# A change to a kernel

A Trainium2 kernel in raw Bass. Each change is traced through the code before it is run; then its result is given, and at the end why.

## The inputs

From the reference program:

~~~python
D_MODEL = 1024
BATCH = 1
SEQ = 512
DEPTH = 2
MIX_A = 512
MLSTM_HEADS = 4
MLSTM_DH = MIX_A // MLSTM_HEADS
MLSTM_CHUNK = 128
CONV_K = 4
MIX_B = D_MODEL - MIX_A
S5_GROUP = 16
S5_GROUPS = MIX_B // S5_GROUP
S5_STATE = 64
DT_MIN = 1e-3
DT_MAX = 1e-1
IN_A = 4 * MIX_A + 2 * MLSTM_HEADS + MIX_B
NSA_HEADS = 16
NSA_KV = 4
NSA_DH = D_MODEL // NSA_HEADS
KV_W = NSA_KV * NSA_DH
CMP_BLOCK = 32
CMP_STRIDE = 16
CMP_HIDDEN = 256
SEL_BLOCK = 64
SEL_TOPK = 16
WINDOW = 512
NSA_QBLOCK = 32
IN_C = D_MODEL + 6 * KV_W + 3 * NSA_HEADS
FORCE = 1e9
REL_BUCKETS = 32
REL_MAX_DIST = 128
MOE_GROUPS = 4
MOE_PER_GROUP = 4
MOE_EXPERTS = MOE_GROUPS * MOE_PER_GROUP
MOE_HIDDEN = 256
MOE_TOPK = 2
N_EVEN = (DEPTH + 1) // 2
N_ODD = DEPTH // 2
EPS = 1e-6
NEG = -1e30
kernel_name = 'hybrid_mlstm_s5_nsa_hmoe'
~~~

The reference program's inputs, by name, type and shape:

~~~text
x: float32 [1, 512, 1024]
c: float32 [1, 1024]
rel_bias: float32 [32, 16]
ada_w: float32 [2, 2, 1024, 3072]
ada_b: float32 [2, 2, 3072]
norm_g: float32 [2, 2, 1024]
final_g: float32 [1024]
a_w_in: float32 [1, 1024, 2568]
a_conv: float32 [1, 4, 1024]
a_b_i: float32 [1, 4]
a_b_f: float32 [1, 4]
a_head_g: float32 [1, 512]
s5_lam_re: float32 [1, 32, 64]
s5_lam_im: float32 [1, 32, 64]
s5_log_dt: float32 [1, 32]
s5_b_re: float32 [1, 32, 64, 16]
s5_b_im: float32 [1, 32, 64, 16]
s5_c_re: float32 [1, 32, 16, 64]
s5_c_im: float32 [1, 32, 16, 64]
s5_d: float32 [1, 32, 16]
s5_glu_w: float32 [1, 32, 16, 16]
s5_glu_b: float32 [1, 32, 16]
a_w_out: float32 [1, 1024, 1024]
n_w_in: float32 [1, 1024, 2608]
n_b_gate: float32 [1, 48]
n_cmp_pos: float32 [1, 2, 32, 64]
n_cmp_w1: float32 [1, 2, 2048, 256]
n_cmp_b1: float32 [1, 2, 256]
n_cmp_w2: float32 [1, 2, 256, 64]
n_cmp_b2: float32 [1, 2, 64]
n_w_out: float32 [1, 1024, 1024]
r_grp_w: float32 [2, 1024, 4]
r_grp_b: float32 [2, 4]
r_exp_w: float32 [2, 1024, 4, 4]
r_exp_b: float32 [2, 4, 4]
e_w_gate: float32 [2, 16, 1024, 256]
e_w_up: float32 [2, 16, 1024, 256]
e_w_down: float32 [2, 16, 256, 1024]
~~~

## The kernel

This version passes the check below. Parts that the changes do not touch are left out, as marked.

~~~python
from contextlib import ExitStack
import numpy as np
import concourse.bass as bass
from concourse import mybir
F32 = mybir.dt.float32
U32 = mybir.dt.uint32
ALU = mybir.AluOpType
ACT = mybir.ActivationFunctionType
AX = mybir.AxisListType
P = 128
T = 512
D = 1024
KD = D // P
# ... lines 14 to 16 left out
G5, S5P, S5C = 32, 64, 16
TAU = 8
NCH = T // TAU
NPW = TAU + 1
NH, NKV, R, DH = 16, 4, 4, 64
# ... lines 22 to 26 left out
EPS = 1e-6
# ... lines 28 to 33 left out
PB = 128
CC = 256
PI = float(np.pi)
C1 = 6.28125
# ... lines 38 to 45 stand in the diff
for _h in range(MH):
    STAGES += [("ml_h", 1 + NT + 2)] + [(f"ada1_{_h + 1}", 1)]
# ... lines 48 to 67 left out
for _n, (_, _i, _b) in enumerate(STEPS):
# ... lines 69 to 87 left out
def expert_chunks(l):
    out = []
# ... lines 90 to 96 stand in the diff
          + expert_chunks(0) + [("nin", 0, 0), ("nin", 0, 1)]
          + [x for c in range(8) for x in (("ada", 3, c), ("nin", 0, c + 2))]
# ... lines 99 to 101 left out
PLACE, LAST = {}, {}
# ... lines 103 to 122 left out
def dims(ap, *free, off=0):
    return bass.AP(tensor=ap.tensor, offset=ap.offset + off, ap=[list(ap.ap[0])] + [list(f) for f in free])
def build(nc, a, onehot, out):
# ... lines 126 to 128 left out
    with ExitStack() as ctx:
# ... lines 130 to 135 left out
        xT = sb("xT", [P, KD, T])
        hT = sb("hT", [P, KD, T])
        mixT = sb("mixT", [P, KD, T])
        arena = sb("arena", [P, 27136])
        ident = sb("ident", [P, P])
        ones = sb("ones", [P, P])
        par = sb("par", [P, 128 + 96])
        mod = sb("mod", [P, 4, 24])
        amul = sb("amul", [P, KD])
        sil = sb("sil", [P, KD])
        rstd = sb("rstd", [P, T])
        small = sb("small", [P, 96])
        def region(start, shape, parts=P, of=arena):
            n = int(np.prod(shape))
            ap = of[0:parts, start:start + n]
            if len(shape) == 1:
                return ap
            letters = "abcde"[:len(shape)]
            return ap.rearrange(f"p ({' '.join(letters)}) -> p {' '.join(letters)}",
                                **{x: s for x, s in zip(letters[1:], shape[1:])})
        Mt = region(0, [G5, P])
        ET = region(4096, [G5, P])
        Vaug = region(4096, [NT, MH, 129])
        F9 = region(8192, [G5, NPW, S5C])
        twc = region(12800, [G5, NCH])
        tws = region(14848, [G5, NCH])
        hmx = region(12800, [NT, MH, P])
        uk = region(16896, [G5, TAU, S5C])
        uk2 = region(16896, [TAU, MA], parts=NCH)
        Gk = region(16896, [G5, P], parts=16)
        ea = region(16896, [G5, NCH])
        za = region(18944, [G5, NCH])
# ... lines 168 to 170 left out
        Ba = region(20992, [G5, S5C])
        Bb = region(21504, [G5, S5C])
        Ca = region(22016, [G5, S5C])
        Cb = region(22528, [G5, S5C])
        Bba = region(23040, [G5, S5C])
        Bbb = region(23552, [G5, S5C])
        pc = region(24064, [G5, NPW])
        ps = region(24352, [G5, NPW])
        pt = region(24640, [G5, NPW])
        crow = region(25088, [2, 4, P])
        lrow = region(26112, [2, P], parts=32)
        s5s = region(26368, [16, G5])
        Ea = region(0, [G5, TAU, S5C], of=mixT[:, :, :].rearrange("p a b -> p (a b)"))
        so = region(0, [NT, MA], of=mixT[:, :, :].rearrange("p a b -> p (a b)"))
        F9f = region(8192, [G5, NPW * S5C])
# ... lines 186 to 214 left out
        Pw = region(20488, [4, T])
# ... lines 216 to 221 stand in the diff
        w2k = region(24968, [2, P])
# ... lines 223 to 226 left out
        tab = region(6144, [NH], parts=33)
# ... lines 228 to 232 left out
        frs = region(4096, [1024], parts=NH)
        osb = region(8192, [NT, D])
        wif = sb("wif", [P, KD, 8])
        gluc = region(7184, [G5, S5C])
        blk = region(7696, [TAU])
        vecs = sb("vecs", [P, 8])
        d5 = sb("d5", [16, G5])
        glub = sb("glub", [P, G5])
# ... lines 241 to 244 left out
        ct1 = region(2 * (T + 3), [T], of=misc)
# ... lines 246 to 249 left out
        sgn = sb("sgn", [P, 1])
        tokn = sb("tokn", [P, NT])
        jj = sb("jj", [P, P])
# ... lines 253 to 255 left out
        wsem = [sem(f"chunk_in{i}") for i in range(NSLOT + NXS)]
# ... lines 257 to 263 stand in the diff
                 "qk_ready", "v_ready", "so_ready", "arg_ready", "dexp_ready", "w_ready", "hm_ready",
                 "mixh_ready", "mix_ready", "x_upd", "dve_chain", "act_chain", "pool_chain", "dbg_out",
# ... lines 266 to 271 left out
        S = {n: sem(n) for n in names}
        xg_in = [sem(f"xg_in{i}") for i in range(4)]
        def bank(stage, i=0):
            return banks[TILE[(stage, i)][0]]
        def wait_full(eng, stage, i=0):
            b, nth = TILE[(stage, i)]
            eng.wait_ge(full[b], nth + 1)
        def wait_bank(eng, stage, i=0):
            b, nth = TILE[(stage, i)]
            if nth:
                eng.wait_ge(free[b], nth)
        def wait_read(eng, stage, i=0):
            b, nth = TILE[(stage, i)]
            eng.wait_ge(free[b], nth + 1)
        def fsem(stage, i=0):
            return full[TILE[(stage, i)][0]]
        def rsem(stage, i=0):
            return free[TILE[(stage, i)][0]]
        block = ctx.enter_context(nc.Block())
        def chunk(kind, m, c):
            s = PLACE[(kind, m, c)][0]
            return ring[:, s, :, :] if s < NSLOT else xring[s - NSLOT]
        @block.sync
        def _(sp):
# ... lines 296 to 320 left out
            for kind, m, c in CHUNKS:
                s, count, former = PLACE[(kind, m, c)]
                if s >= NSLOT and (m, s) not in in_arena:
                    in_arena.add((m, s))
                    sp.wait_ge(S["x_upd"], KD * (2 * m + 1))
                if former:
                    k0, m0, c0 = former
                    if k0 == "cw":
                        sp.wait_ge(S["cw_used"], 2 * m0 + c0 + 1)
                    elif k0 == "ada" and m0 == 3:
                        sp.wait_ge(S["ada_sum"], 24 + c0 + 1)
                    elif k0 == "ada":
                        sp.wait_ge(ada_used, 12 * m0 + c0 + 1)
                    else:
                        wait_full(sp, *LAST_TILE[(k0, m0, c0)])
                dst = chunk(kind, m, c)
                w = src[kind](m, c)
                if kind == "ed":
                    dst = dst.rearrange("p k c -> p (k c)").rearrange("p (k c) -> p k c", c=D)
                w = w.rearrange("(p k) c -> p k c" if kind in ("eg", "eu") else "(k p) c -> p k c", p=P)
                sp.dma_start(dst, w).then_inc(wsem[s], 16)
            for t in range(NT):
                sp.wait_ge(S["out_ready"], 2 * t + 2)
                sp.dma_start(out[0, t * P:(t + 1) * P, :], osb[:, t, :]).then_inc(S["out_sem"], 16)
            sp.wait_ge(S["out_sem"], 16 * NT)
        def wait_chunk(eng, kind, m, c):
            s, count, _ = PLACE[(kind, m, c)]
            eng.wait_ge(wsem[s], 16 * count)
# ... lines 349 to 352 left out
        def _(pe):
            mm, tr = nc.tensor.matmul, nc.tensor.transpose
            pe.wait_ge(S["const_ready"], 1)
            pe.wait_ge(S["x_in"], 16 * NT)
# ... lines 357 to 361 left out
            wait_bank(pe, "param")
            pe.wait_ge(S["raw_in"], RAW_IN)
            b = bank("param")
            tr(b[:, 0:128], raw[:, 0, :], ident[:, :])
# ... lines 366 to 371 stand in the diff
                    last = tr(bank("ct", s)[:, t * P:(t + 1) * P], crow[:, s, t, :], ident[:, :])
                last.then_inc(fsem("ct", s), 1)
            for i in range(2):
                wait_bank(pe, "fvec", i)
                if i == 0:
# ... lines 377 to 428 stand in the diff
                    for t in range(NT):
# ... lines 430 to 434 left out
            def ch_proj(stage, kind, m, cs, first=0):
                for n, c in enumerate(cs):
                    wait_chunk(pe, kind, m, c)
                    for j in range(2):
                        i = first + 2 * n + j
                        wait_bank(pe, stage, i)
                        for k in range(KD):
                            last = mm(bank(stage, i)[:, :], chunk(kind, m, c)[:, k, j * P:(j + 1) * P], hT[:, k, :],
                                      start=(k == 0), stop=(k == KD - 1))
# ... lines 444 to 449 stand in the diff
                for q in range(4):
                    last = tr(bank("u2", i)[0:NCH, q * P:(q + 1) * P],
# ... lines 452 to 457 stand in the diff
                last = tr(bank("ut", g // 8)[:, (g % 8) * NCH:(g % 8 + 1) * NCH],
# ... lines 459 to 470 stand in the diff
                    wait_bank(pe, "s5_e1", g // 8)
                    pe.wait_ge(S["ug_ready"], 4)
                    pe.wait_ge(S["et_ready"], 8)
                last = mm(bank("s5_e1", g // 8)[:, (g % 8) * NCH:(g % 8 + 1) * NCH], ET[:, g, :], Ug[:, g, :],
                          start=True, stop=True)
                if g % 8 == 7:
                    last.then_inc(fsem("s5_e1", g // 8), 1)
            for i in range(4):
                wait_bank(pe, "s5_eb", i)
                pe.wait_ge(S["ea_ready"], i + 1)
                mm(bank("s5_eb", i)[:, :], perm[:, :], ea[:, 8 * i:8 * i + 8, :].rearrange("p a b -> p (a b)"),
                   start=True, stop=True).then_inc(fsem("s5_eb", i), 1)
# ... lines 483 to 511 left out
            for i in range(8):
                st, ii = ("s5_k", i) if i < 4 else ("s5_t", i - 4)
# ... lines 514 to 740 left out
            for n in range(NI + 3):
# ... lines 742 to 762 left out
                if n >= 3:
# ... lines 764 to 768 left out
                    if b == 0:
                        half = 128 * (hp % 2)
# ... lines 771 to 792 left out
        def _(act):
            AC = nc.scalar.activation
            cnt = [0]
            def link(ins):
                cnt[0] += 1
                ins.then_inc(S["act_chain"], 1)
                act.wait_ge(S["act_chain"], cnt[0])
# ... lines 800 to 807 left out
            act.wait_ge(S["const_ready"], 1)
            for s, r, ap in rows:
                d(raw[r:r + ap.shape[0], s, :], ap).then_inc(S["raw_in"], 16)
            for half in range(2):
# ... lines 812 to 860 stand in the diff
                AC(rstd[:, :], rstd[:, :], ACT.Sqrt).then_inc(S["sqrt_ready"], 1)
# ... lines 862 to 879 stand in the diff
            AC(grow[:, 2, :], grow[:, 2, :], ACT.Ln, bias=1.0).then_inc(S["act_gate"], 1)
            act.wait_ge(S["arg_ready"], 2)
            AC(grow[:, 1, :], grow[:, 1, :], ACT.Exp).then_inc(S["act_gate"], 1)
            def conv_tile(st, i, n):
                wait_full(act, st, i)
                if n >= 2:
                    act.wait_ge(S["conv_ready"], n - 1)
                AC(cpad[:, n % 2, 3:], bank(st, i)[:, :], ACT.Copy).then_inc(S["cpad_ready"], 1)
                act.wait_ge(S["cpad_ready"], n + 1)
                nc.scalar.nop().then_inc(rsem(st, i), 1)
            def conv_sig(n):
# ... lines 891 to 893 left out
                AC(ct1[:, :], qkT[:, n, :], ACT.Sigmoid).then_inc(S["sig_ready"], 1)
# ... lines 895 to 900 stand in the diff
                   ACT.Copy).then_inc(S["ea_ready"], 1)
                act.wait_ge(S["ea_ready"], i + 1)
                nc.scalar.nop().then_inc(rsem("s5_e1", i), 1)
            for n in range(4, 8):
                conv_tile("qk2", n - 4, n)
# ... lines 906 to 1079 left out
            for i in range(8):
                wait_full(act, "xo", i)
                AC(osb[:, i // 2, (i % 2) * T:(i % 2 + 1) * T], bank("xo", i)[:, :], ACT.Copy).then_inc(S["out_ready"], 1)
        @block.vector
        def _(dve):
            V = nc.vector
            cnt = [0]
            def link(ins):
                cnt[0] += 1
                ins.then_inc(S["dve_chain"], 1)
# ... lines 1090 to 1122 stand in the diff
                link(V.tensor_scalar(t, x, 1.0 / (2 * PI), MAGIC, ALU.mult, ALU.add))
                link(V.tensor_scalar(t, t, MAGIC, None, ALU.subtract))
                for part in (C1, C2, C3):
                    link(V.tensor_scalar(c, t, -part, None, ALU.mult))
                    link(V.tensor_tensor(x, x, c, ALU.add))
                link(V.tensor_scalar(x, x, 3.1415925, -3.1415925, ALU.min, ALU.max))
                link(V.tensor_scalar(c, x, -1.0, None, ALU.mult))
                link(V.tensor_tensor(c, x, c, ALU.max))
# ... lines 1131 to 1136 stand in the diff
            signal(S["dve_s5"])
            dve.wait_ge(S["act_s5"], 4)
# ... lines 1139 to 1155 left out
            link(V.tensor_tensor(t1, t1, t2, ALU.subtract))
# ... lines 1157 to 1168 stand in the diff
            bB = dims(Bbb[:, 0, :], [S5C, G5], [0, TAU], [1, S5C])
            t4 = Mt.rearrange("p g (t c) -> p g t c", t=TAU)
            link(V.tensor_tensor(Ea, pcr, bA, ALU.mult))
# ... lines 1172 to 1232 stand in the diff
            link(V.tensor_scalar(li, bank("gates", 0)[0:4, :], vecs[0:4, 0:1], None, ALU.add))
            signal(rsem("gates", 0))
            wait_full(dve, "gates", 1)
            link(V.tensor_scalar(lf, bank("gates", 1)[0:4, :], vecs[0:4, 1:2], None, ALU.add))
            signal(rsem("gates", 1))
# ... lines 1238 to 1243 stand in the diff
            link(V.tensor_tensor_scan(sc, nM, lf, 0.0, ALU.mult, ALU.add))
            link(V.tensor_tensor(A, li, sc, ALU.subtract))
# ... lines 1246 to 1270 left out
                link(V.tensor_tensor(f2(za[:, sl]), bank("s5_eb", i)[:, :], f2(tws[:, sl]), ALU.mult))
                signal(rsem("s5_eb", i))
# ... lines 1273 to 1291 left out
            dve.wait_ge(S["glu_in"], 16 * TAU)
            for i in range(4):
# ... lines 1294 to 1297 left out
                if i == 0:
                    ada_part(1, 0)
                wait_full(dve, "s5_glu", i)
# ... lines 1301 to 1307 stand in the diff
                sl = slice(8 * i, 8 * i + 8)
                link(V.tensor_tensor(f2(Ug[:, sl]), f2(za[:, sl]), f2(ea[:, sl]), ALU.mult))
                signal(S["ys_ready"])
            for i in range(8):
                st, ii = ("s5_k", i) if i < 4 else ("s5_t", i - 4)
                wait_full(dve, st, ii)
                link(V.tensor_copy(uk2[:, :, 64 * i:64 * i + 64].rearrange("p t (g c) -> p g t c", c=S5C),
                                   bank(st, ii)[0:NCH, :].rearrange("p (g t c) -> p g t c", t=TAU, c=S5C)))
                signal(rsem(st, ii))
# ... lines 1317 to 1655 left out
        def _(pool):
            G = nc.gpsimd
            cnt = [0]
            def link(ins):
                cnt[0] += 1
                ins.then_inc(S["pool_chain"], 1)
                pool.wait_ge(S["pool_chain"], cnt[0])
# ... lines 1663 to 1678 left out
            link(G.iota(tokn[:, :], pattern=[[P, NT]], base=-4096, channel_multiplier=1,
                        allow_small_or_imprecise_dtypes=True))
# ... lines 1681 to 1691 stand in the diff
            pool.wait_ge(S["st_ready"], 1)
# ... lines 1693 to 1700 left out
            pool.dma_start(headg[:, :], a["a_head_g"].rearrange("o g -> (o g)").partition_broadcast(P)).then_inc(S["headg_in"], 16)
# ... lines 1702 to 1747 left out
            pool.dma_start(b2v[:, :], a["n_cmp_b2"][0, 1].partition_broadcast(P)).then_inc(S["nsa_in"], 16)
            pool.dma_start(bng[:, :], a["n_b_gate"][0].partition_broadcast(P)).then_inc(S["nsa_in"], 16)
            pool.wait_ge(S["f_out"], 16)
            pool.wait_ge(S["x_upd"], 2 * KD)
            for p in range(0, P, REP):
                pool.dma_start(biasT[p:p + REP, :, :],
                               bass.AP(tensor=bias_d.tensor, offset=bias_d.offset + P - 1 - p,
                                       ap=[[1023, REP], [REP * 1024, NH], [1, T]])).then_inc(S["bias_in"], 16)
            ada_sums(3)
# ... lines 1757 to 1764 stand in the diff
    ratio = np.log(np.maximum(dist, 1).astype(np.float32) / np.float32(exact)) / np.float32(np.log(MAXD / exact))
# ... lines 1766 to 1768 left out
def kernel(**inputs):
# ... lines 1770 to 1778 left out
    onehot = nc.dram_tensor("in_onehot", [33, 1024], F32, kind="ExternalInput").ap()
# ... lines 1780 to 1783 left out
~~~

## The check

Each version is built for the chip and then run in the instruction-level simulator with its race detector on. The run must end, and the outputs must be finite and agree with the reference within bounds. A version can fail by a data race, a semaphore race, a deadlock, NaN or inf, wrong values, a read of memory that it has not written, or a refusal by the build. The simulator fills memory that was never written with NaN and refuses most reads of bytes that still belong to an earlier tile.

## Change 1, to the kernel above

~~~diff
--- before.py
+++ after.py
@@ -38,8 +38,9 @@
 C2 = float(np.float32(2 * np.pi - C1))
 C3 = float(2 * np.pi - C1 - C2)
 MAGIC = 12582912.0
-STAGES = [("x", KD), ("param", 1), ("ct", 2), ("fvec", 2), ("ada0", 1), ("s5_e", 8), ("s5_g", 8), ("norm0", 1),
-          ("u", 4), ("u2", 8), ("ut", 4), ("gates", 2), ("qk", 4), ("s5_e1", 4), ("s5_eb", 4), ("qk2", 4),
+STAGES = [("x", KD), ("param", 1), ("adap", 1), ("norm0", 1), ("adap", 1), ("ct", 2), ("fvec", 2), ("adap", 2), ("ada0", 1),
+          ("u", 4), ("adap", 2), ("ada0g", 1), ("gates", 2), ("s5_e", 8), ("u2", 8), ("s5_g", 8), ("ut", 4), ("qk", 4),
+          ("s5_e1", 4), ("s5_eb", 4), ("qk2", 4),
           ("s5_zb", 4), ("s5_y", 4), ("v", 8), ("ada1_0", 1), ("s5_glu", 4), ("o", 8), ("s5_k", 4), ("s5_t", 4),
           ("gcol", 1)]
 STAGES += [("ml_h", 4)]
@@ -90,7 +91,8 @@
     for e in range(NI2 + 1):
         out += [(w, l, e) for w in ("eg", "eu") if e < NI2] + [("ed", l, e - 1)] * (e > 0)
     return out
-CHUNKS = ([("ada", 0, c) for c in range(12)] + [("ain", 0, c) for c in (8, 9, 0, 1, 2, 3, 4, 5)]
+CHUNKS = ([("ada", 0, c) for c in range(8)] + [("ain", 0, 8), ("ain", 0, 9)] + [("ada", 0, c) for c in range(8, 12)]
+          + [("ain", 0, c) for c in (0, 1, 2, 3, 4, 5)]
           + [("ada", 1, 0), ("ada", 1, 1), ("ain", 0, 6), ("ain", 0, 7)] + [("ada", 1, c) for c in range(2, 12)]
           + [("aout", 0, 0), ("aout", 0, 1), ("ada", 2, 0), ("ada", 2, 1), ("aout", 0, 2), ("aout", 0, 3)]
           + [("ada", 2, c) for c in range(2, 12)]
@@ -216,6 +218,8 @@
         PTc = region(22536, [4, T])
         Pr = region(16384, [3, 2, T])
         PTr = region(19456, [3, 2, T])
+        arow = region(6160, [2, 2, CC])
+        silz = region(7184, [KD, 32])
         oh = region(5120, [1024], parts=33)
         chid = region(22536, [2, 2, NKV, 32])
         wng = region(24584, [KD, 48])
@@ -257,7 +261,7 @@
         ada_used = sem("ada_used")
         full = [sem(f"bank_full{i}") for i in range(8)]
         free = [sem(f"bank_free{i}") for i in range(8)]
-        names = ["x_in", "raw_in", "small_in", "const_ready", "x_ready", "par_ready", "sil_ready", "mod_ready",
+        names = ["x_in", "raw_in", "dt_in", "c_in", "small_in", "angle", "pool_s5", "twiddle", "rows_ready", "rows_used", "const_ready", "x_ready", "par_ready", "sil_ready", "mod_ready",
                  "pow_ready", "e_ready", "et_ready", "g_ready", "m_in", "sq_ready", "h_part", "h_ready",
                  "uk_ready", "ug_ready", "act_s5", "dve_s5", "ea_ready", "za_ready", "xs_ready", "y_ready",
                  "ys_ready", "glu_in", "glu_ready", "gates_ready", "gcol_ready", "cpad_ready", "conv_ready", "sig_ready",
@@ -366,6 +370,51 @@
             tr(b[:, 128:224], raw[0:96, 1, :], ident[0:96, 0:96])
             tr(b[:, 224:256], lrow[:, 0, :], ident[0:32, 0:32])
             tr(b[:, 256:288], lrow[:, 1, :], ident[0:32, 0:32]).then_inc(fsem("param"), 1)
+            def ada_rows(q):
+                wait_bank(pe, "adap", q)
+                pe.wait_ge(S["sil_ready"], 1)
+                b = bank("adap", q)
+                for c in (2 * q, 2 * q + 1):
+                    wait_chunk(pe, "ada", 0, c)
+                    o = CC * (c % 2)
+                    for k in range(KD):
+                        g = k % 4
+                        last = mm(b[32 * g:32 * g + 32, o:o + CC], silz[:, k, :], chunk("ada", 0, c)[:, k, :],
+                                  start=(k < 4), stop=(k >= 4), skip_group_check=True)
+                    last.then_inc(ada_used, 1)
+                nc.tensor.nop().then_inc(fsem("adap", q), 1)
+            def ada_columns(q, stage):
+                if q in (0, 4):
+                    wait_bank(pe, stage)
+                pe.wait_ge(S["rows_ready"], q + 1)
+                for j in range(4):
+                    last = mm(bank(stage)[:, 4 * q + j:4 * q + j + 1], arow[:, q % 2, j // 2, P * (j % 2):P * (j % 2) + P],
+                              ones[:, 0:1], start=True, stop=True)
+                last.then_inc(S["rows_used"], 1)
+            def ada(m, chunks, stage, i=0):
+                wait_bank(pe, stage, i)
+                pe.wait_ge(S["sil_ready"], 1)
+                for c in chunks:
+                    w = chunk("ada", m, c)
+                    pe.wait_ge(S["ada_sum"], 12 * (m - 1) + c + 1)
+                    for j in range(2):
+                        last = mm(bank(stage, i)[:, 2 * c + j:2 * c + j + 1], w[:, 0, j * P:(j + 1) * P],
+                                  ones[:, 0:1], start=True, stop=True)
+                    last.then_inc(ada_used, 1)
+                mm(bank(stage, i)[:, 32:33], ones[:, :], sil[:, 0:1], start=True, stop=True).then_inc(fsem(stage, i), 1)
+            def ada_part(m, q):
+                ada(m, (2 * q, 2 * q + 1), f"ada{m}_{q}")
+            def norm(m):
+                wait_bank(pe, f"norm{m}")
+                b = bank(f"norm{m}")
+                for k in range(KD):
+                    pe.wait_ge(S["sq_ready"], KD * m + k + 1)
+                    last = mm(b[:, :], ones[:, :], hT[:, k, :], start=(k == 0), stop=(k == KD - 1))
+                last.then_inc(fsem(f"norm{m}"), 1)
+            ada_rows(0)
+            norm(0)
+            ada_rows(1)
+            pe.wait_ge(S["c_in"], 16 * 4)
             for s in range(2):
                 wait_bank(pe, "ct", s)
                 for t in range(4):
@@ -377,52 +426,13 @@
                     pe.wait_ge(S["oh_in"], 32)
                 mm(bank("fvec", i)[0:NH, :], tab[:, :], oh[:, T * i:T * i + T], start=True,
                    stop=True).then_inc(fsem("fvec", i), 1)
-            def ada(m, chunks, stage, i=0):
-                wait_bank(pe, stage, i)
-                pe.wait_ge(S["sil_ready"], 1)
-                for c in chunks:
-                    w = chunk("ada", m, c)
-                    if m:
-                        pe.wait_ge(S["ada_sum"], 12 * (m - 1) + c + 1)
-                        for j in range(2):
-                            last = mm(bank(stage, i)[:, 2 * c + j:2 * c + j + 1], w[:, 0, j * P:(j + 1) * P],
-                                      ones[:, 0:1], start=True, stop=True)
-                        last.then_inc(ada_used, 1)
-                        continue
-                    wait_chunk(pe, "ada", m, c)
-                    for j in range(2):
-                        for k in range(KD):
-                            last = mm(bank(stage, i)[:, 2 * c + j:2 * c + j + 1], w[:, k, j * P:(j + 1) * P],
-                                      sil[:, k:k + 1], start=(k == 0), stop=(k == KD - 1))
-                    last.then_inc(ada_used, 1)
-                mm(bank(stage, i)[:, 32:33], ones[:, :], sil[:, 0:1], start=True, stop=True).then_inc(fsem(stage, i), 1)
-            def ada_part(m, q):
-                ada(m, (2 * q, 2 * q + 1), f"ada{m}_{q}")
-            def norm(m):
-                wait_bank(pe, f"norm{m}")
-                b = bank(f"norm{m}")
-                for k in range(KD):
-                    pe.wait_ge(S["sq_ready"], KD * m + k + 1)
-                    last = mm(b[:, :], ones[:, :], hT[:, k, :], start=(k == 0), stop=(k == KD - 1))
-                last.then_inc(fsem(f"norm{m}"), 1)
-            ada(0, range(12), "ada0")
-            for g in range(G5):
-                if g % 4 == 0:
-                    wait_bank(pe, "s5_e", g // 4)
-                    pe.wait_ge(S["e_ready"], 1)
-                last = tr(bank("s5_e", g // 4)[:, (g % 4) * P:(g % 4 + 1) * P],
-                          Ea[:, g].rearrange("p a b -> p (a b)"), ident[:, :])
-                if g % 4 == 3:
-                    last.then_inc(fsem("s5_e", g // 4), 1)
-            for g in range(G5):
-                if g % 4 == 0:
-                    wait_bank(pe, "s5_g", g // 4)
-                    pe.wait_ge(S["pow_ready"], 1)
-                last = mm(bank("s5_g", g // 4)[0:16, (g % 4) * P:(g % 4 + 1) * P], Bba[:, g, :],
-                          F9f[:, g, 0:P], start=True, stop=True)
-                if g % 4 == 3:
-                    last.then_inc(fsem("s5_g", g // 4), 1)
-            norm(0)
+            ada_rows(2)
+            ada_columns(0, "ada0")
+            ada_columns(1, "ada0")
+            ada_rows(3)
+            ada_columns(2, "ada0")
+            ada_columns(3, "ada0")
+            nc.tensor.nop().then_inc(fsem("ada0"), 1)
             def tok_proj(stage, kind, m, cs, lhs, nwait=False):
                 for n, c in enumerate(cs):
                     wait_chunk(pe, kind, m, c)
@@ -444,6 +454,25 @@
                         last.then_inc(fsem(stage, i), 1)
             pe.wait_ge(S["h_ready"], KD)
             ch_proj("u", "ain", 0, (8, 9))
+            ada_rows(4)
+            ada_rows(5)
+            ada_columns(4, "ada0g")
+            ada_columns(5, "ada0g")
+            nc.tensor.nop().then_inc(fsem("ada0g"), 1)
+            for s in range(2):
+                wait_bank(pe, "gates", s)
+                for k in range(KD):
+                    last = mm(bank("gates", s)[0:4, :], wif[:, k, 4 * s:4 * s + 4], hT[:, k, :],
+                              start=(k == 0), stop=(k == KD - 1))
+                last.then_inc(fsem("gates", s), 1)
+            for g in range(G5):
+                if g % 4 == 0:
+                    wait_bank(pe, "s5_e", g // 4)
+                    pe.wait_ge(S["e_ready"], 1)
+                last = tr(bank("s5_e", g // 4)[:, (g % 4) * P:(g % 4 + 1) * P],
+                          Ea[:, g].rearrange("p a b -> p (a b)"), ident[:, :])
+                if g % 4 == 3:
+                    last.then_inc(fsem("s5_e", g // 4), 1)
             for i in range(8):
                 wait_bank(pe, "u2", i)
                 pe.wait_ge(S["ut_ready"], 4)
@@ -452,6 +481,14 @@
                               dims(Ug[:, 8 * (i // 2), :], [TAU, NCH], off=4 * (i % 2) + q), ident[:, :])
                 last.then_inc(fsem("u2", i), 1)
             for g in range(G5):
+                if g % 4 == 0:
+                    wait_bank(pe, "s5_g", g // 4)
+                    pe.wait_ge(S["pow_ready"], 1)
+                last = mm(bank("s5_g", g // 4)[0:16, (g % 4) * P:(g % 4 + 1) * P], Bba[:, g, :],
+                          F9f[:, g, 0:P], start=True, stop=True)
+                if g % 4 == 3:
+                    last.then_inc(fsem("s5_g", g // 4), 1)
+            for g in range(G5):
                 if g % 8 == 0:
                     wait_bank(pe, "ut", g // 8)
                     pe.wait_ge(S["uk_ready"], 8)
@@ -459,12 +496,6 @@
                           uk[0:NCH, g].rearrange("p a b -> p (a b)"), ident[0:NCH, 0:NCH])
                 if g % 8 == 7:
                     last.then_inc(fsem("ut", g // 8), 1)
-            for s in range(2):
-                wait_bank(pe, "gates", s)
-                for k in range(KD):
-                    last = mm(bank("gates", s)[0:4, :], wif[:, k, 4 * s:4 * s + 4], hT[:, k, :],
-                              start=(k == 0), stop=(k == KD - 1))
-                last.then_inc(fsem("gates", s), 1)
             ch_proj("qk", "ain", 0, (0, 1))
             for g in range(G5):
                 if g % 8 == 0:
@@ -812,49 +843,40 @@
                 d(raw[84:85, 1, 64 * half:64 * half + 64], a["n_cmp_b2"][0, 0:1, :]).then_inc(S["raw_in"], 16)
                 for s, key in enumerate(("s5_lam_re", "s5_lam_im")):
                     d(lrow[:, s, 64 * half:64 * half + 64], a[key][0]).then_inc(S["raw_in"], 16)
-                for s in range(2):
-                    key = ("s5_c_re", "s5_c_im")[(half + s) % 2]
-                    d(crow[:, s, :, 64 * half:64 * half + 64],
-                      a[key][0].rearrange("(t g) c p -> (g c) t p", g=8)).then_inc(S["raw_in"], 16)
-            assert RAW_IN == 16 * (7 + 2 * 5)
-            for half in range(2):
-                for s, dst in enumerate((Ba, Bb)):
-                    key = ("s5_b_re", "s5_b_im")[(half + s) % 2]
-                    d(dst[64 * half:64 * half + 64], a[key][0].rearrange("g p c -> p g c")).then_inc(S["small_in"], 16)
-            d(s5s[:, 0, :], a["s5_log_dt"].rearrange("o g -> (o g)").partition_broadcast(P)).then_inc(S["small_in"], 16)
-            d(wif[:, :, :], a["a_w_in"][0, :, 2048:2056].rearrange("(k p) c -> p k c", p=P)).then_inc(S["small_in"], 16)
-            d(d5[:, :], a["s5_d"][0].rearrange("g c -> c g"), allow_slow_non_contiguous=True).then_inc(S["small_in"], 16)
-            d(vecs[0:4, 0:1], a["a_b_i"].rearrange("o h -> h o")).then_inc(S["small_in"], 16)
-            d(vecs[0:4, 1:2], a["a_b_f"].rearrange("o h -> h o")).then_inc(S["small_in"], 16)
-            for tau in range(TAU):
-                d(glub[16 * tau:16 * tau + 16, :], a["s5_glu_b"][0].rearrange("g c -> c g"),
-                  allow_slow_non_contiguous=True).then_inc(S["small_in"], 16)
-            assert SMALL_IN == 16 * (4 + 5 + TAU)
+            assert RAW_IN == 16 * (7 + 2 * 3)
             for j in range(KD):
                 wait_full(act, "x", j)
                 AC(xT[:, j, :], bank("x", j)[:, :], ACT.Copy).then_inc(rsem("x", j), 1)
             nc.scalar.nop().then_inc(S["x_ready"], 1)
             act.wait_ge(S["par_ready"], 1)
             AC(small[:, 0:KD], par[:, PB:PB + 8], ACT.Sigmoid).then_inc(S["act_gate"], 1)
-            act.wait_ge(S["small_in"], SMALL_IN)
+            for k in range(KD):
+                AC(hT[:, k, :], xT[:, k, :], ACT.Square).then_inc(S["sq_ready"], 1)
+            act.wait_ge(S["dt_in"], 16)
             AC(s5s[:, 1, :], s5s[:, 0, :], ACT.Exp).then_inc(S["act_s5"], 1)
+            def ada_row(q):
+                wait_full(act, "adap", q)
+                if q >= 2:
+                    act.wait_ge(S["rows_used"], q - 1)
+                AC(arow[:, q % 2].rearrange("p a b -> p (a b)"), bank("adap", q)[:, :], ACT.Copy).then_inc(S["rows_ready"], 1)
+                act.wait_ge(S["rows_ready"], q + 1)
+                nc.scalar.nop().then_inc(rsem("adap", q), 1)
             act.wait_ge(S["dve_s5"], 1)
             AC(ps[:, :, :], pc[:, :, :], ACT.Exp).then_inc(S["act_s5"], 1)
+            ada_row(0)
+            act.wait_ge(S["var_ready"], 1)
+            AC(rstd[:, :], rstd[:, :], ACT.Sqrt).then_inc(S["sqrt_ready"], 1)
+            ada_row(1)
             act.wait_ge(S["dve_s5"], 2)
             AC(F9[:, :, :, 0], F9[:, :, :, 0], ACT.Sin).then_inc(S["act_s5"], 1)
             AC(F9[:, :, :, 1], F9[:, :, :, 1], ACT.Sin).then_inc(S["act_s5"], 1)
-            act.wait_ge(S["dve_s5"], 3)
-            AC(tws[:, :, :], tws[:, :, :], ACT.Sin).then_inc(S["act_s5"], 1)
-            AC(twc[:, :, :], twc[:, :, :], ACT.Sin).then_inc(S["act_s5"], 1)
-            act.wait_ge(S["f_out"], 16)
-            for i in range(8):
-                wait_full(act, "s5_e", i)
-                AC(ET[:, 4 * i:4 * i + 4, :].rearrange("p a b -> p (a b)"), bank("s5_e", i)[:, :],
-                   ACT.Copy).then_inc(rsem("s5_e", i), 1)
-            nc.scalar.nop().then_inc(S["et_ready"], 8)
+            ada_row(2)
+            ada_row(3)
+            for k in range(KD):
+                act.wait_ge(S["h_part"], k + 1)
+                AC(hT[:, k, :], hT[:, k, :], ACT.Identity, bias=mod[:, 0, k:k + 1]).then_inc(S["h_ready"], 1)
             def norm(m):
-                if m:
-                    act.wait_ge(S["x_upd"], KD * m)
+                act.wait_ge(S["x_upd"], KD * m)
                 for k in range(KD):
                     AC(hT[:, k, :], xT[:, k, :], ACT.Square).then_inc(S["sq_ready"], 1)
                 act.wait_ge(S["var_ready"], m + 1)
@@ -862,18 +884,32 @@
                 for k in range(KD if m < 4 else 0):
                     act.wait_ge(S["h_part"], KD * m + k + 1)
                     AC(hT[:, k, :], hT[:, k, :], ACT.Identity, bias=mod[:, m, k:k + 1]).then_inc(S["h_ready"], 1)
-            norm(0)
             for i in range(4):
                 wait_full(act, "u", i)
+                if i == 0:
+                    wait_full(act, "ct", 1)
+                    act.wait_ge(S["angle"], 2)
                 AC(Ug[:, 8 * i:8 * i + 8, :].rearrange("p a b -> p (a b)"), bank("u", i)[:, :],
                    ACT.Copy).then_inc(S["ut_ready"], 1)
                 act.wait_ge(S["ut_ready"], i + 1)
                 nc.scalar.nop().then_inc(rsem("u", i), 1)
+            ada_row(4)
+            ada_row(5)
+            act.wait_ge(S["f_out"], 16)
+            act.wait_ge(S["rows_used"], 6)
+            for i in range(8):
+                wait_full(act, "s5_e", i)
+                AC(ET[:, 4 * i:4 * i + 4, :].rearrange("p a b -> p (a b)"), bank("s5_e", i)[:, :],
+                   ACT.Copy).then_inc(rsem("s5_e", i), 1)
+            nc.scalar.nop().then_inc(S["et_ready"], 8)
             for i in range(4):
                 wait_full(act, "ut", i)
                 AC(Ug[:, 8 * i:8 * i + 8, :].rearrange("p a b -> p (a b)"), bank("ut", i)[:, :],
                    ACT.Copy).then_inc(rsem("ut", i), 1)
             nc.scalar.nop().then_inc(S["ug_ready"], 4)
+            act.wait_ge(S["twiddle"], 1)
+            AC(tws[:, :, :], tws[:, :, :], ACT.Sin).then_inc(S["act_s5"], 1)
+            AC(twc[:, :, :], twc[:, :, :], ACT.Sin).then_inc(S["act_s5"], 1)
             act.wait_ge(S["arg_ready"], 1)
             AC(grow[:, 2, :], grow[:, 2, :], ACT.Exp).then_inc(S["act_gate"], 1)
             act.wait_ge(S["act_gate"], 2)
@@ -895,6 +931,7 @@
             for n in range(4):
                 conv_tile("qk", n, n)
                 conv_sig(n)
+            act.wait_ge(S["m_in"], 16 * TAU)
             for i in range(4):
                 wait_full(act, "s5_e1", i)
                 AC(ea[:, 8 * i:8 * i + 8, :].rearrange("p a b -> p (a b)"), bank("s5_e1", i)[:, :],
@@ -1090,33 +1127,53 @@
                 dve.wait_ge(S["dve_chain"], cnt[0])
             def signal(s, n=1):
                 V.nop().then_inc(s, n)
+            def ada_out(m, lo, n, stage, i=0):
+                wait_full(dve, stage, i)
+                link(V.tensor_tensor(mod[:, m, lo:lo + n], bank(stage, i)[:, lo:lo + n], par[:, 24 * m + lo:24 * m + lo + n], ALU.add))
+                signal(rsem(stage, i))
+            def ada_part(m, q):
+                ada_out(m, 4 * q, 4, f"ada{m}_{q}")
+            def variance(m):
+                st = f"norm{m}"
+                wait_full(dve, st)
+                link(V.tensor_scalar(rstd[:, :], bank(st)[:, :], 1.0 / D, EPS, ALU.mult, ALU.add))
+                signal(rsem(st))
+                signal(S["var_ready"])
+            def normalize(m):
+                if m == 0:
+                    dve.wait_ge(S["x_ready"], 1)
+                if m == 0:
+                    ada_out(0, 0, 16, "ada0")
+                if m == 4:
+                    link(V.tensor_copy(amul[:, :], par[:, PB + 40:PB + 48]))
+                else:
+                    link(V.scalar_tensor_tensor(out=amul[:, :], in0=mod[:, m, 8:16], scalar=1.0,
+                                                in1=par[:, PB + 8 + 8 * m:PB + 16 + 8 * m], op0=ALU.add, op1=ALU.mult))
+                dve.wait_ge(S["sqrt_ready"], m + 1)
+                link(V.reciprocal(rstd[:, :], rstd[:, :]))
+                for k in range(KD):
+                    V.scalar_tensor_tensor(out=hT[:, k, :], in0=xT[:, k, :], scalar=amul[:, k:k + 1],
+                                           in1=rstd[:, :], op0=ALU.mult, op1=ALU.mult).then_inc(S["h_part"], 1)
+            def norm(m):
+                variance(m)
+                normalize(m)
             wait_full(dve, "param")
             link(V.tensor_copy(par[:, :], bank("param")[:, 0:224]))
             lre, lim = s5s[:, 2, :], s5s[:, 3, :]
             link(V.tensor_copy(s5s[:, 2:4, :].rearrange("p a b -> p (a b)"), bank("param")[:, 224:288]))
             V.nop().then_inc(rsem("param"), 1)
             signal(S["par_ready"])
-            wait_full(dve, "ct", 0)
-            dve.wait_ge(S["const_ready"], 1)
-            link(V.tensor_scalar(Ca.rearrange("p a b -> p (a b)"), bank("ct", 0)[:, :], sgn[:, 0:1], None, ALU.mult))
-            signal(rsem("ct", 0))
-            wait_full(dve, "ct", 1)
-            link(V.tensor_scalar(Cb.rearrange("p a b -> p (a b)"), bank("ct", 1)[:, :], -1.0, None, ALU.mult))
-            signal(rsem("ct", 1))
+            link(V.memset(silz.rearrange("p a b -> p (a b)"), 0.0))
             dve.wait_ge(S["act_gate"], 1)
+            link(V.tensor_tensor(silz[:, :, 0], small[:, 0:KD], par[:, PB:PB + 8], ALU.mult))
             link(V.tensor_tensor(sil[:, :], small[:, 0:KD], par[:, PB:PB + 8], ALU.mult))
             signal(S["sil_ready"])
-            for i in range(2):
-                wait_full(dve, "fvec", i)
-                link(V.tensor_copy(frs[:, T * (1 - i):T * (1 - i) + T], dims(bank("fvec", i)[0:NH, :], [-1, T], off=T - 1)))
-                signal(rsem("fvec", i))
-            signal(S["f_ready"])
-            dve.wait_ge(S["small_in"], SMALL_IN)
-            link(V.tensor_scalar(Bb[0:64].rearrange("p a b -> p (a b)"), Bb[0:64].rearrange("p a b -> p (a b)"), -1.0, None, ALU.mult))
+            dve.wait_ge(S["const_ready"], 1)
             dve.wait_ge(S["act_s5"], 1)
             are, ang = s5s[:, 4, :], s5s[:, 5, :]
             link(V.tensor_tensor(are, lre, s5s[:, 1, :], ALU.mult))
             link(V.tensor_tensor(ang, lim, s5s[:, 1, :], ALU.mult))
+            signal(S["angle"])
             def outer(o, x, n):
                 link(V.tensor_tensor(o, dims(x, [1, G5], [0, n]), dims(jj[:, :], [0, G5], [1, n]), ALU.mult))
             def reduce_angle(x, t, c):
@@ -1131,6 +1188,7 @@
                 link(V.tensor_scalar(c, c, -1.0, PI / 2, ALU.mult, ALU.add))
             outer(pc[:, :, :], are, NPW)
             signal(S["dve_s5"])
+            variance(0)
             sx, cx = F9[:, :, :, 0], F9[:, :, :, 1]
             outer(sx, ang, NPW)
             reduce_angle(sx, pt[:, :, :], cx)
@@ -1157,12 +1215,26 @@
             link(V.tensor_tensor(ki, t1, iv, ALU.mult))
             krb, kib = dims(kr, [1, G5], [0, S5C]), dims(ki, [1, G5], [0, S5C])
             tmp = Ea[:, :, 0, :]
+            dve.wait_ge(S["small_in"], SMALL_IN)
+            link(V.tensor_scalar(Bb[0:64].rearrange("p a b -> p (a b)"), Bb[0:64].rearrange("p a b -> p (a b)"), -1.0, None, ALU.mult))
             link(V.tensor_tensor(Bba, Ba, krb, ALU.mult))
             link(V.tensor_tensor(tmp, Bb, kib, ALU.mult))
             link(V.tensor_tensor(Bba, Bba, tmp, ALU.add))
             link(V.tensor_tensor(Bbb, Bb, krb, ALU.mult))
             link(V.tensor_tensor(tmp, Ba, kib, ALU.mult))
             link(V.tensor_tensor(Bbb, Bbb, tmp, ALU.subtract))
+            wait_full(dve, "ct", 0)
+            link(V.tensor_scalar(Ca.rearrange("p a b -> p (a b)"), bank("ct", 0)[:, :], sgn[:, 0:1], None, ALU.mult))
+            signal(rsem("ct", 0))
+            wait_full(dve, "ct", 1)
+            link(V.tensor_scalar(Cb.rearrange("p a b -> p (a b)"), bank("ct", 1)[:, :], -1.0, None, ALU.mult))
+            signal(rsem("ct", 1))
+            for i in range(2):
+                wait_full(dve, "fvec", i)
+                link(V.tensor_copy(frs[:, T * (1 - i):T * (1 - i) + T], dims(bank("fvec", i)[0:NH, :], [-1, T], off=T - 1)))
+                signal(rsem("fvec", i))
+            signal(S["f_ready"])
+            normalize(0)
             pcr = dims(pc[:, 0, :], [NPW, G5], [-1, TAU], [0, S5C], off=TAU - 1)
             psr = dims(ps[:, 0, :], [NPW, G5], [-1, TAU], [0, S5C], off=TAU - 1)
             bA = dims(Bba[:, 0, :], [S5C, G5], [0, TAU], [1, S5C])
@@ -1172,61 +1244,17 @@
             link(V.tensor_tensor(t4, psr, bB, ALU.mult))
             link(V.tensor_tensor(Ea, Ea, t4, ALU.add))
             signal(S["e_ready"])
-            cA = dims(Ca[:, 0, :], [S5C, G5], [0, NPW], [1, S5C])
-            cB = dims(Cb[:, 0, :], [S5C, G5], [0, NPW], [1, S5C])
-            pcf = dims(pc[:, 0, :], [NPW, G5], [1, NPW], [0, S5C])
-            psf = dims(ps[:, 0, :], [NPW, G5], [1, NPW], [0, S5C])
-            tf = region(12800, [G5, NPW, S5C])
-            link(V.tensor_tensor(F9, pcf, cA, ALU.mult))
-            link(V.tensor_tensor(tf, psf, cB, ALU.mult))
-            link(V.tensor_tensor(F9, F9, tf, ALU.add))
+            tf = region(0, [G5 // 2, NPW, S5C])
+            for g in (0, G5 // 2):
+                cA = dims(Ca[:, g, :], [S5C, G5 // 2], [0, NPW], [1, S5C])
+                cB = dims(Cb[:, g, :], [S5C, G5 // 2], [0, NPW], [1, S5C])
+                pcf = dims(pc[:, g, :], [NPW, G5 // 2], [1, NPW], [0, S5C])
+                psf = dims(ps[:, g, :], [NPW, G5 // 2], [1, NPW], [0, S5C])
+                link(V.tensor_tensor(F9[:, g:g + G5 // 2], pcf, cA, ALU.mult))
+                link(V.tensor_tensor(tf, psf, cB, ALU.mult))
+                link(V.tensor_tensor(F9[:, g:g + G5 // 2], F9[:, g:g + G5 // 2], tf, ALU.add))
             signal(S["pow_ready"])
-            link(V.tensor_scalar(ang, ang, float(TAU), None, ALU.mult))
-            outer(tws, ang, NCH)
-            reduce_angle(tws, za, twc)
-            signal(S["dve_s5"])
-            def ada_out(m, lo, n, stage, i=0):
-                wait_full(dve, stage, i)
-                link(V.tensor_tensor(mod[:, m, lo:lo + n], bank(stage, i)[:, lo:lo + n], par[:, 24 * m + lo:24 * m + lo + n], ALU.add))
-                signal(rsem(stage, i))
-            def ada_part(m, q):
-                ada_out(m, 4 * q, 4, f"ada{m}_{q}")
-            ada_out(0, 0, 24, "ada0")
-            link(V.memset(Mt, 0.0))
-            for i in range(8):
-                wait_full(dve, "s5_g", i)
-                link(V.tensor_copy(Gk[:, 4 * i:4 * i + 4, :].rearrange("p a b -> p (a b)"), bank("s5_g", i)[0:16, :]))
-                signal(rsem("s5_g", i))
-            dd = ct1[0:16, :].rearrange("p (g c) -> p g c", g=G5)
-            link(V.tensor_tensor(dd, dims(ident[0:16, :], [0, G5], [1, S5C]), dims(d5[:, :], [1, G5], [0, S5C]), ALU.mult))
-            link(V.tensor_tensor(Gk[:, :, 0:S5C], Gk[:, :, 0:S5C], dd, ALU.add))
-            signal(S["g_ready"])
-            def norm(m):
-                if m == 4:
-                    link(V.tensor_copy(amul[:, :], par[:, PB + 40:PB + 48]))
-                else:
-                    link(V.scalar_tensor_tensor(out=amul[:, :], in0=mod[:, m, 8:16], scalar=1.0,
-                                                in1=par[:, PB + 8 + 8 * m:PB + 16 + 8 * m], op0=ALU.add, op1=ALU.mult))
-                st = f"norm{m}"
-                wait_full(dve, st)
-                link(V.tensor_scalar(rstd[:, :], bank(st)[:, :], 1.0 / D, EPS, ALU.mult, ALU.add))
-                signal(rsem(st))
-                signal(S["var_ready"])
-                dve.wait_ge(S["sqrt_ready"], m + 1)
-                link(V.reciprocal(rstd[:, :], rstd[:, :]))
-                for k in range(KD):
-                    V.scalar_tensor_tensor(out=hT[:, k, :], in0=xT[:, k, :], scalar=amul[:, k:k + 1],
-                                           in1=rstd[:, :], op0=ALU.mult, op1=ALU.mult).then_inc(S["h_part"], 1)
-            dve.wait_ge(S["x_ready"], 1)
-            norm(0)
-            dve.wait_ge(S["m_in"], 16 * TAU)
-            for n in range(8):
-                wait_full(dve, "u2", n)
-                g0, q = 8 * (n // 2), 4 * (n % 2)
-                link(V.tensor_copy(uk[0:NCH, g0:g0 + 8, q:q + 4, :],
-                                   bank("u2", n)[0:NCH, :].rearrange("p (t g c) -> p g t c", t=4, c=S5C)))
-                signal(rsem("u2", n))
-                signal(S["uk_ready"])
+            ada_out(0, 16, 8, "ada0g")
             wait_full(dve, "gates", 0)
             li, lf, sc = (grow[:, i, :] for i in range(3))
             A, E5, nM = li, lf, rstd[0:MH, :]
@@ -1238,6 +1266,26 @@
             link(V.tensor_scalar(sc, lf, -1.0, None, ALU.mult))
             link(V.tensor_tensor(sc, lf, sc, ALU.min))
             signal(S["arg_ready"])
+            dve.wait_ge(S["pool_s5"], 1)
+            for n in range(8):
+                wait_full(dve, "u2", n)
+                g0, q = 8 * (n // 2), 4 * (n % 2)
+                link(V.tensor_copy(uk[0:NCH, g0:g0 + 8, q:q + 4, :],
+                                   bank("u2", n)[0:NCH, :].rearrange("p (t g c) -> p g t c", t=4, c=S5C)))
+                signal(rsem("u2", n))
+                signal(S["uk_ready"])
+            link(V.scalar_tensor_tensor(out=twc, in0=tws, scalar=-1.0, in1=tws, op0=ALU.mult, op1=ALU.max))
+            link(V.tensor_scalar(twc, twc, -1.0, PI / 2, ALU.mult, ALU.add))
+            signal(S["twiddle"])
+            wait_full(dve, "ut", 3)
+            for i in range(8):
+                wait_full(dve, "s5_g", i)
+                link(V.tensor_copy(Gk[:, 4 * i:4 * i + 4, :].rearrange("p a b -> p (a b)"), bank("s5_g", i)[0:16, :]))
+                signal(rsem("s5_g", i))
+            dd = ct1[0:16, :].rearrange("p (g c) -> p g c", g=G5)
+            link(V.tensor_tensor(dd, dims(ident[0:16, :], [0, G5], [1, S5C]), dims(d5[:, :], [1, G5], [0, S5C]), ALU.mult))
+            link(V.tensor_tensor(Gk[:, :, 0:S5C], Gk[:, :, 0:S5C], dd, ALU.add))
+            signal(S["g_ready"])
             dve.wait_ge(S["act_gate"], 3)
             link(V.scalar_tensor_tensor(out=lf, in0=lf, scalar=0.0, in1=sc, op0=ALU.min, op1=ALU.subtract))
             link(V.memset(nM, 1.0))
@@ -1301,7 +1349,7 @@
                 for g in range(8 * i, 8 * i + 8):
                     V.tensor_scalar(ea[:, g, :], bank("s5_glu", i)[:, (g % 8) * NCH:(g % 8 + 1) * NCH],
                                     glub[:, g:g + 1], None, ALU.add).then_inc(S["dve_s5"], 1)
-                dve.wait_ge(S["dve_s5"], 3 + 8 * i + 8)
+                dve.wait_ge(S["dve_s5"], 2 + 8 * i + 8)
                 signal(rsem("s5_glu", i))
                 signal(S["rs_ready"])
                 dve.wait_ge(S["act_s5"], 6 + i + 1)
@@ -1681,11 +1729,43 @@
             link(G.iota(jj[:, :], pattern=[[1, P]], base=0, channel_multiplier=0,
                         allow_small_or_imprecise_dtypes=True))
             G.nop().then_inc(S["const_ready"], 1)
+            d = pool.dma_start
+            d(s5s[:, 0, :], a["s5_log_dt"].rearrange("o g -> (o g)").partition_broadcast(P)).then_inc(S["dt_in"], 16)
+            for half in range(2):
+                for s in range(2):
+                    key = ("s5_c_re", "s5_c_im")[(half + s) % 2]
+                    d(crow[:, s, :, 64 * half:64 * half + 64],
+                      a[key][0].rearrange("(t g) c p -> (g c) t p", g=8)).then_inc(S["c_in"], 16)
+            for half in range(2):
+                for s, dst in enumerate((Ba, Bb)):
+                    key = ("s5_b_re", "s5_b_im")[(half + s) % 2]
+                    d(dst[64 * half:64 * half + 64], a[key][0].rearrange("g p c -> p g c")).then_inc(S["small_in"], 16)
             link(G.memset(tab[32:33, :], NEG))
-            pool.dma_start(tab[0:32, :], a["rel_bias"]).then_inc(S["oh_in"], 16)
-            pool.dma_start(oh[:, :], onehot).then_inc(S["oh_in"], 16)
+            d(tab[0:32, :], a["rel_bias"]).then_inc(S["oh_in"], 16)
+            d(oh[:, :], onehot).then_inc(S["oh_in"], 16)
+            d(wif[:, :, :], a["a_w_in"][0, :, 2048:2056].rearrange("(k p) c -> p k c", p=P)).then_inc(S["small_in"], 16)
+            d(d5[:, :], a["s5_d"][0].rearrange("g c -> c g"), allow_slow_non_contiguous=True).then_inc(S["small_in"], 16)
+            d(vecs[0:4, 0:1], a["a_b_i"].rearrange("o h -> h o")).then_inc(S["small_in"], 16)
+            d(vecs[0:4, 1:2], a["a_b_f"].rearrange("o h -> h o")).then_inc(S["small_in"], 16)
+            for tau in range(TAU):
+                d(glub[16 * tau:16 * tau + 16, :], a["s5_glu_b"][0].rearrange("g c -> c g"),
+                  allow_slow_non_contiguous=True).then_inc(S["small_in"], 16)
+            assert SMALL_IN == 16 * (4 + 4 + TAU)
+            pool.wait_ge(S["angle"], 1)
+            link(G.tensor_scalar(s5s[:, 13, :], s5s[:, 5, :], float(TAU), None, ALU.mult))
+            link(G.tensor_tensor(tws, dims(s5s[:, 13, :], [1, G5], [0, NCH]), dims(jj[:, :], [0, G5], [1, NCH]), ALU.mult))
+            G.nop().then_inc(S["angle"], 1)
+            link(G.tensor_scalar(za, tws, 1.0 / (2 * PI), MAGIC, ALU.mult, ALU.add))
+            link(G.tensor_scalar(za, za, MAGIC, None, ALU.subtract))
+            for part in (C1, C2, C3):
+                link(G.tensor_scalar(twc, za, -part, None, ALU.mult))
+                link(G.tensor_tensor(tws, tws, twc, ALU.add))
+            link(G.tensor_scalar(tws, tws, 3.1415925, -3.1415925, ALU.min, ALU.max))
+            G.nop().then_inc(S["pool_s5"], 1)
             pool.wait_ge(S["f_ready"], 1)
             pool.dma_start(bias_d, dims(frs[:, 0:1], [0, REP], [1, 1024])).then_inc(S["f_out"], 16)
+            pool.wait_ge(S["pow_ready"], 1)
+            link(G.memset(Mt.rearrange("p a b -> p (a b)"), 0.0))
             pool.wait_ge(S["g_ready"], 1)
             for tau in range(TAU):
                 pool.dma_start(Mt[16 * tau:16 * tau + 16, :, 16 * tau:P], Gk[:, :, 0:P - 16 * tau]).then_inc(S["m_in"], 16)
@@ -1757,8 +1837,8 @@
             wait_full(pool, "ao", NH // 2 - 1)
             gathers(1)
 NSA_IN = 16 * 6
-RAW_IN = 16 * 17
-SMALL_IN = 16 * 17
+RAW_IN = 16 * 13
+SMALL_IN = 16 * 16
 def bucket_rows():
     dist = np.arange(2 * T) - T
     exact = BUCKETS // 2
~~~

### Trace

1. The hunks, in order.
- `STAGES`: adds `adap` (6 tiles) and `ada0g`, and moves `norm0`, `ct`, `fvec`, `u`, `gates`, `s5_e`, `u2`, `s5_g`, `ut`. Touches PSUM bank use.
- `CHUNKS`: `ain` 8, 9 come before `ada` 8..11.
- Regions: `arow` at 6160..7184, `silz` at 7184..7440.
- `names`: seven new semaphores.
- PE: `ada_rows`, `ada_columns`, early `norm(0)`; `s5_e` after `u` and `gates`; `s5_g` between `u2` and `ut`.
- Act: DMAs moved out, new `ada_row`, Sin of `tws`/`twc` after `ut`, wait on `m_in`.
- DVE: norm split, `ct`/`fvec` later, `tf` at 0, twiddle split, `Gk` copies after `wait_full(dve, "ut", 3)`.
- Pool: takes the DMAs and the twiddle angle, and the memset of `Mt`.
- Constants: `RAW_IN` 16*13, `SMALL_IN` 16*16, `dve_s5` base 2.

2. DMA counts. The raw loads are 7 + 2*(1 raw + 2 `lrow`) = 13, which matches. The small loads are 4 (B) + 4 (`wif`, `d5`, two `vecs`) + 8 (`glub`) = 16, which matches. `crow` has 4 loads and PE waits `S["c_in"], 16 * 4`. The first PE read of `wif` is in `gates`, behind `h_ready`; DVE passes `small_in` before `normalize(0)`, so that read is ordered. Closed.

3. Is the accumulation in `ada_rows` sound? For one c, k=0..3 start in quadrants 0..3 at columns o..o+256, and k=4..7 add in the same quadrants. For odd c, start clears the bits over the bank in each quadrant, as the Trainium skill's PSUM page states. The even group there is already complete and its data stays. `silz` holds the value in column 0 and zeros elsewhere, so each quadrant has one non-zero row. `arow` against `ones[:, 0:1]` sums the four rows. Column 4q+j is chunk 2q+j//2, half j%2. Values close.

4. Reuse of `arow`: Act at q=2 waits `rows_used` 1, and at q=5 waits 4, so slot q%2 has been read. `ET` (4096..8192) covers `arow` and `silz`, and also `oh`, `tab` and `frs`. Act waits `f_out` 16 and `rows_used` 6 before `ET`, which follows every PE read of them. Closed.

5. Does the early write of `Ug` destroy live data? The copy writes eight groups from 512 columns, so a group is NCH = 64 wide and `Ug` has 2048 words. Its start is in a line left out. The added waits on `ct` 1 and `angle` 2 fit a place over `crow` and `s5s`. The DVE reads of `s5s` for kr, ki precede `normalize(0)`, hence `h_ready`; the Pool reads precede `angle` 2. No printed line shows a fault.

6. Counts: `act_s5` runs 1 (Exp), 2 (Exp), 4 (two Sin), 6 (two later Sin). DVE waits 4 after its own `dve_s5` 2. With the third signal gone the glu wait is 2+8i+8: for i=0 that is 10, for i=3 it is 34. They agree. `angle` goes 1 by DVE, then 2 by Pool only after its wait on 1, so the increments are ordered.

7. Regions at the twiddle: Pool writes `tws`, `twc`, `za`; DVE waits `pool_s5` before `uk` (16896..20992) covers `za`. `tf` is 16*9*16 = 2304 words inside `Mt`, and Pool clears `Mt` after `pow_ready`. `ea` covers `Gk`, and Act now waits `m_in` 128 before writing it. `Gk` also covers `uk`, which is the reason for the new DVE wait on `ut` 3. That wait needs its own test against the banks.

8. Bank walk of the early part. There are eight banks, `full` and `free` both being built over `range(8)`. The assignment lines are left out; taking banks in turn, `x` is 0..7, `param` 0, `adap0` 1, `norm0` 2, `adap1` 3, `ct` 4, 5, `fvec` 6, 7, `adap2`, `adap3` 0, 1, `ada0` 2, `u` 3..6, `adap4`, `adap5` 7, 0, `ada0g` 1, `gates` 2, 3, `s5_e` 4..7, 0..3. Each has its former tile released: `u1` and `u2` by the DVE `ct` signals, `u3` by `fvec` 0, `gates0` by `ada_out(0, 0, 16, ...)`, `s5_e5` by `ada_out(0, 16, 8, ...)`, `s5_e6` and `s5_e7` by the DVE `gates` signals. PE issues `gates` before `s5_e`, so DVE can reach those. No cycle here.

9. Next, `u2` takes 4..7, 0..3 after Act releases `s5_e`. DVE copies all eight into `uk` and releases them, giving `uk_ready` 8. `s5_g` takes 4..7, 0..3 again, eight tiles. PE runs `wait_bank(pe, "s5_g", g // 4)` for tiles 0..7, all satisfiable, and fills all eight banks.

10. Then PE comes to `wait_bank(pe, "ut", g // 8)` with g=0. In turn order `ut` 0 is on bank 4, whose former tile is `s5_g` 0. PE therefore needs `rsem("s5_g", 0)`. Who gives it? Only DVE: `signal(rsem("s5_g", i))` inside the `Gk` loop. In front of that loop stands `wait_full(dve, "ut", 3)`. That needs `last.then_inc(fsem("ut", g // 8), 1)` at g=31, which comes after `ut` 0 on the same PE queue. PE waits for DVE and DVE waits for PE.

11. Could another bank assignment open it? `wait_bank` asks for `free[b]` to reach the number of earlier tiles on that bank. All eight `s5_g` tiles must be full before PE reaches `ut`, and none is released before `ut` 3. If two `s5_g` tiles shared a bank, the second would already wait for ever. If they do not share, they occupy all eight banks and `ut` 0 finds none. The result does not rest on the left-out order. Nor do other engines release `s5_g`: the Act loops release `s5_e` and `ut`, and Pool waits for `g_ready`, which lies behind the same loop.

12. Did the former order have this cycle? There DVE released `s5_g` before `norm(0)` with no wait on `ut`, so the cycle is made by this diff.

13. Remaining places: Pool's `tensor_scalar` and `tensor_tensor` use SBUF operands only, chained with waits; slot 13 of `s5s` may have another user in left-out lines, not settled. Both come ahead of the stall.

14. Weighing: the row products, region reuse and counts hold as printed. The cycle between the PE `ut` bank wait and the DVE wait on `ut` 3 is independent of timing and is met on every schedule. The forecast is a deadlock.

Verdict before the run: it deadlocks (chance of passing: 4 in 100).

### Result

The version failed with a data race.

~~~text
RaceCondition: Single-core race (core 0)
READ(xT) without proper synchronization with prior op WRITE(xT) which is Activation instruction #15, but this READ is only synchronized with Activation instructions through #14.
Prior Instruction I-6614 : ACT Activation wait:S[bank_full1]>=1 out=[dt.float32@xT_set+512:[[4096, 128], [1, 512]]] in=[dt.float32@bank1_set:[[512, 128], [1, 512]], 0, 1, 0] func=ActivationFunctionType.Copy  update:S[bank_free1]++1
Current Instruction I-6631 : ACT Activation out=[dt.float32@hT_set+512:[[4096, 128], [1, 512]]] in=[dt.float32@xT_set+512:[[4096, 128], [1, 512]], 0, 1, 0] func=ActivationFunctionType.Square  update:S[sq_ready]++1
~~~

## Trying a fix

The message names two Activation instructions: `Copy` I-6614, #15, writes `xT` at offset 512 and increments `bank_free1`; `Square` I-6631 reads it. The change moved the Squares forward. Between them Act waits only for `par_ready`, which reaches back to the first copy through bank 0: #14. The repair waits for each copy's increment, which `wait_read` names. The same slip stands on PE: `nop` signals `adap`, `ada0` and `ada0g` full without waiting for matmuls, although `ada_used` and `rows_used` count them. Steps 10 and 11 also hold: eight `s5_g` tiles hold all banks, `ut` needs one, and DVE frees none before `ut` 3. Placing `ut` before `s5_g` on PE and in `STAGES` keeps the guard of `uk`.

~~~diff
--- before.py
+++ after.py
@@ -40,5 +40,5 @@
 MAGIC = 12582912.0
 STAGES = [("x", KD), ("param", 1), ("adap", 1), ("norm0", 1), ("adap", 1), ("ct", 2), ("fvec", 2), ("adap", 2), ("ada0", 1),
-          ("u", 4), ("adap", 2), ("ada0g", 1), ("gates", 2), ("s5_e", 8), ("u2", 8), ("s5_g", 8), ("ut", 4), ("qk", 4),
+          ("u", 4), ("adap", 2), ("ada0g", 1), ("gates", 2), ("s5_e", 8), ("u2", 8), ("ut", 4), ("s5_g", 8), ("qk", 4),
           ("s5_e1", 4), ("s5_eb", 4), ("qk2", 4),
           ("s5_zb", 4), ("s5_y", 4), ("v", 8), ("ada1_0", 1), ("s5_glu", 4), ("o", 8), ("s5_k", 4), ("s5_t", 4),
@@ -383,4 +383,5 @@
                                   start=(k < 4), stop=(k >= 4), skip_group_check=True)
                     last.then_inc(ada_used, 1)
+                pe.wait_ge(ada_used, 2 * q + 2)
                 nc.tensor.nop().then_inc(fsem("adap", q), 1)
             def ada_columns(q, stage):
@@ -433,4 +434,5 @@
             ada_columns(2, "ada0")
             ada_columns(3, "ada0")
+            pe.wait_ge(S["rows_used"], 4)
             nc.tensor.nop().then_inc(fsem("ada0"), 1)
             def tok_proj(stage, kind, m, cs, lhs, nwait=False):
@@ -459,4 +461,5 @@
             ada_columns(4, "ada0g")
             ada_columns(5, "ada0g")
+            pe.wait_ge(S["rows_used"], 6)
             nc.tensor.nop().then_inc(fsem("ada0g"), 1)
             for s in range(2):
@@ -482,4 +485,12 @@
                 last.then_inc(fsem("u2", i), 1)
             for g in range(G5):
+                if g % 8 == 0:
+                    wait_bank(pe, "ut", g // 8)
+                    pe.wait_ge(S["uk_ready"], 8)
+                last = tr(bank("ut", g // 8)[:, (g % 8) * NCH:(g % 8 + 1) * NCH],
+                          uk[0:NCH, g].rearrange("p a b -> p (a b)"), ident[0:NCH, 0:NCH])
+                if g % 8 == 7:
+                    last.then_inc(fsem("ut", g // 8), 1)
+            for g in range(G5):
                 if g % 4 == 0:
                     wait_bank(pe, "s5_g", g // 4)
@@ -489,12 +500,4 @@
                 if g % 4 == 3:
                     last.then_inc(fsem("s5_g", g // 4), 1)
-            for g in range(G5):
-                if g % 8 == 0:
-                    wait_bank(pe, "ut", g // 8)
-                    pe.wait_ge(S["uk_ready"], 8)
-                last = tr(bank("ut", g // 8)[:, (g % 8) * NCH:(g % 8 + 1) * NCH],
-                          uk[0:NCH, g].rearrange("p a b -> p (a b)"), ident[0:NCH, 0:NCH])
-                if g % 8 == 7:
-                    last.then_inc(fsem("ut", g // 8), 1)
             ch_proj("qk", "ain", 0, (0, 1))
             for g in range(G5):
@@ -852,4 +855,5 @@
             AC(small[:, 0:KD], par[:, PB:PB + 8], ACT.Sigmoid).then_inc(S["act_gate"], 1)
             for k in range(KD):
+                wait_read(act, "x", k)
                 AC(hT[:, k, :], xT[:, k, :], ACT.Square).then_inc(S["sq_ready"], 1)
             act.wait_ge(S["dt_in"], 16)
~~~

Each Square now follows its own copy, and the later increments of that bank are ordered after the counted one. The waits before the PE `nop`s count to 2q+2, 4 and 6, all supplied by earlier matmuls. With `ut` first, Act can release its banks and DVE can pass its wait before copying `Gk`; the tile total is unchanged. The remaining risk is a left-out overlap, such as `grow`, `raw` or slot 13 of `s5s`, or another ordering fault hidden so far. Chance of passing: 64 in 100.

The patched version passed the check.

The pass confirms the patch as a whole, not its hunks singly; it was not run on a chip. It cures the race. "Act waits only for `par_ready`" is false: `wait_full(act, "x", j)` for `x` 2 to 7 also intervenes, without covering copy 1. Bank 0 for `param` is a guess at left-out lines; the wait on copy 0 is likely redundant.

## Why change 1 failed

The rule behind the message, for these two ScalarE instructions: the read needs a wait that covers the same engine's earlier write, or an explicit drain; the Trainium skill's page "VectorE: DVE Perf Modes" likewise says that the DRAIN after each op does not make a same-engine read-after-write safe. Before, Act squared only after `wait_full(act, "s5_e", i)`, behind PE bank waits that likely covered the copies.

Chip harm is unclear: ScalarE is strict FIFO, with other copies, a Sigmoid and a Square between. The page reports one intervening op removing staleness, but on DVE.

The trace in hindsight. No step visited the early Square loop; step 1 mentioned only PE's "early `norm(0)`". The trace never asked whether Act's queue order orders those reads after the copies. Asking which wait replaced the ones in front of the former Squares shows the gap.

The cycle of steps 9 to 11 holds on paper, but no run showed it. Step 14 ranked it first although the Squares come far earlier. The patched version does not have it: `ut` precedes `s5_g` in `STAGES` and on PE.

Step 3 closed "values" and skipped `nc.tensor.nop().then_inc(fsem("adap", q), 1)`. The Trainium skill's PSUM page says a trailing nop is no completion signal, so Act could read the bank early on a chip. The two nops on `fsem("ada0")` and `fsem("ada0g")` share this flaw. The patched version keeps the three nops, each behind a wait on the count that the matmuls raise.

To carry over. When a change moves a read earlier on the engine that wrote the data, list the waits it used to stand behind, and check that a wait or an explicit drain in front of its new place still covers each write, same-engine writes included. Check also that every new increment that reports matmuls as done sits on the last of them or on a later matmul, or on another later instruction, such as a `nop`, that a wait or a drain holds back until they are done.
